# A change to a kernel

A Trainium2 kernel in Tile. Each change is traced through the code before it is run; then its result is given, and at the end why.

## The inputs

From the reference program:

~~~python
D_MODEL = 2048
BATCH = 1
SEQ = 256
DEPTH = 1
N_MIXERS = 3
N_MEM = 256
NORM_EPS = 1e-6
SSD_EXPAND = 2
SSD_INNER = SSD_EXPAND * D_MODEL
SSD_HEADDIM = 64
SSD_HEADS = SSD_INNER // SSD_HEADDIM
SSD_STATE = 128
SSD_GROUPS = 8
SSD_CONV = 4
SSD_CHUNK = 128
SSD_CONV_DIM = SSD_INNER + 2 * SSD_GROUPS * SSD_STATE
SSD_IN_DIM = SSD_INNER + SSD_CONV_DIM + 2 * SSD_HEADS
DT_MIN = 1e-3
DT_MAX = 1e-1
MLSTM_HEADS = 8
MLSTM_QK_DIM = D_MODEL // 2
MLSTM_V_DIM = D_MODEL
MLSTM_QK_HEAD = MLSTM_QK_DIM // MLSTM_HEADS
MLSTM_V_HEAD = MLSTM_V_DIM // MLSTM_HEADS
MLSTM_CHUNK = 128
MLSTM_IN_DIM = 2 * MLSTM_QK_DIM + 2 * MLSTM_V_DIM + 4 * MLSTM_HEADS
RG_WIDTH = D_MODEL
RG_BLOCKS = 8
RG_BLOCK_DIM = RG_WIDTH // RG_BLOCKS
RG_CONV = 4
RG_C = 8.0
RG_A_MIN = 0.9
RG_A_MAX = 0.999
XA_HEADS = 4
XA_HEAD_DIM = D_MODEL // XA_HEADS
FFN_DIM = 5632
FFN_CONV = 3
kernel_name = "bidir_hybrid_ssd_mlstm_rglru_trunk"
~~~

The reference program's inputs, by name, type and shape:

~~~text
x: float32 [1, 256, 2048]
mem: float32 [1, 256, 2048]
mem_norm: float32 [2048]
mix_norm: float32 [1, 2048]
xattn_norm: float32 [1, 2048]
xattn_wq: float32 [1, 2048, 2048]
xattn_wkv: float32 [1, 2048, 4096]
xattn_wo: float32 [1, 2048, 2048]
ffn_norm: float32 [1, 2048]
ffn_w_up: float32 [1, 2048, 11264]
ffn_conv_w: float32 [1, 3, 5632]
ffn_conv_b: float32 [1, 5632]
ffn_w_down: float32 [1, 5632, 2048]
ssd_w_in: float32 [1, 2048, 10368]
ssd_conv_w: float32 [1, 4, 6144]
ssd_conv_b: float32 [1, 6144]
ssd_dt_bias: float32 [1, 2, 64]
ssd_a_log: float32 [1, 2, 64]
ssd_d_skip: float32 [1, 64]
ssd_norm: float32 [1, 4096]
ssd_w_out: float32 [1, 4096, 2048]
mlstm_w_in: float32 [0, 2048, 6176]
mlstm_gate_bias: float32 [0, 4, 8]
mlstm_head_norm: float32 [0, 2048]
mlstm_w_out: float32 [0, 2048, 2048]
rglru_w_in: float32 [0, 2048, 4096]
rglru_conv_w: float32 [0, 4, 2048]
rglru_conv_b: float32 [0, 2048]
rglru_gate_w: float32 [0, 2, 8, 256, 512]
rglru_gate_b: float32 [0, 2, 8, 512]
rglru_lambda: float32 [0, 2, 2048]
rglru_w_out: float32 [0, 2048, 2048]
final_norm: float32 [2048]
~~~

## The kernel

This version passes the check below.

~~~python
from contextlib import ExitStack
import concourse.bass as bass
import concourse.tile as tile
from concourse import mybir
from concourse.masks import make_identity
from concourse._compat import with_exitstack
F32 = mybir.dt.float32
F32R = mybir.dt.float32r
AF = mybir.ActivationFunctionType
ALU = mybir.AluOpType
AX = mybir.AxisListType
P = 128
T = 256
D = 2048
INNER = 4096
GROUPS = 8
FFN = 5632
EPS = 1e-6
HEAD_SCALE = 512.0 ** -0.5
PARAM_WIDTHS = [
    ("g_mix", 16), ("g_xa", 16), ("g_ffn", 16), ("g_mem", 16), ("g_ssd", 32), ("dskip", 32),
    ("conv_w", 192), ("conv_b", 48), ("fconv_w", 132), ("fconv_b", 44), ("dt_bias", 1), ("a_log", 1),
]
PARAM_AT = {}
_at = 0
for _n, _w in PARAM_WIDTHS:
    PARAM_AT[_n] = _at
    _at += _w
NPARAM = _at
@with_exitstack
def kernel_body(
    ctx: ExitStack,
    tc: tile.TileContext,
    x: bass.AP,
    mem: bass.AP,
    params: bass.AP,
    final_norm: bass.AP,
    w_in: bass.AP,
    w_out: bass.AP,
    wq: bass.AP,
    wkv: bass.AP,
    wo: bass.AP,
    w_up: bass.AP,
    w_down: bass.AP,
    out: bass.AP,
):
    nc = tc.nc
    const = ctx.enter_context(tc.tile_pool(name="const", bufs=1))
    dram = ctx.enter_context(tc.tile_pool(name="dram", bufs=1, space=bass.MemoryType.DRAM))
    ring_raw = ctx.enter_context(tc.tile_pool(name="ring_raw", bufs=5))
    ring = ctx.enter_context(tc.tile_pool(name="ring", bufs=4))
    unit_pool = ctx.enter_context(tc.tile_pool(name="unit_pool", bufs=11))
    ps_g = ctx.enter_context(tc.tile_pool(name="ps_g", bufs=2, space=bass.MemoryType.PSUM))
    ps_m = ctx.enter_context(tc.tile_pool(name="ps_m", bufs=4, space=bass.MemoryType.PSUM))
    def sb(pool, shape, tag, dtype=F32, **kw):
        return pool.tile(shape, dtype, tag=tag, name=tag, **kw)
    def psum_g():
        return sb(ps_g, [P, 2, 512], "psg")
    def psum_m():
        return sb(ps_m, [P, 512], "psm")
    par = sb(const, [P, NPARAM], "par")
    nc.gpsimd.dma_start(out=par, in_=params)
    def pcol(name, i=0):
        c = PARAM_AT[name] + i
        return par[:, c:c + 1]
    ident = sb(const, [P, P], "ident")
    make_identity(nc, ident)
    ones = sb(const, [P, P], "ones")
    nc.gpsimd.memset(ones, 1.0)
    tri = sb(const, [P, 2, P], "tri")
    nc.gpsimd.memset(tri, 1.0)
    nc.gpsimd.affine_select(out=tri[:, 0, :], in_=tri[:, 0, :], compare_op=ALU.is_ge, fill=0.0,
                            base=0, pattern=[[1, P]], channel_multiplier=-1)
    nc.gpsimd.affine_select(out=tri[:, 1, :], in_=tri[:, 1, :], compare_op=ALU.is_ge, fill=0.0,
                            base=0, pattern=[[-1, P]], channel_multiplier=1)
    def new_unit():
        both = sb(unit_pool, [P, 4, 2, T], "unit", F32R)
        return both[:, :, 0, :], both[:, :, 1, :], both
    def split_scaled(unit, j, src, gcol):
        hi, lo, _ = unit
        nc.scalar.activation(out=hi[:, j, :], in_=src, func=AF.Identity, scale=gcol)
        nc.vector.scalar_tensor_tensor(out=lo[:, j, :], in0=src, scalar=gcol,
                                       in1=hi[:, j, :].bitcast(F32), op0=ALU.mult, op1=ALU.subtract)
    def split_plain(hi, lo, src):
        nc.scalar.copy(out=hi, in_=src)
        nc.vector.tensor_tensor(out=lo, in0=src, in1=hi.bitcast(F32), op=ALU.subtract)
    def load_raw(wv, k0, cols):
        width = sum(n for _, n in cols)
        kc = 1024 // width
        raw = sb(ring_raw, [P, kc, width], "raw")
        at = 0
        for c0, n in cols:
            nc.sync.dma_start(out=raw[:, :, at:at + n], in_=wv[:, k0:k0 + kc, c0:c0 + n])
            at += n
        return raw
    def load_weights(wv, k0, cols, raw=None):
        width = sum(n for _, n in cols)
        kc = 1024 // width
        if raw is None:
            raw = load_raw(wv, k0, cols)
        hi = sb(ring, [P, kc, width], "w_hi", F32R)
        lo = sb(ring, [P, kc, width], "w_lo", F32R)
        split_plain(hi, lo, raw)
        return hi, lo
    def kview(w):
        return w.rearrange("(kt p) n -> p kt n", p=P)
    def gemm_feat(units, wv, cols, k_first=0, first_raw=None):
        width = sum(n for _, n in cols)
        nft = width // P
        kc = 1024 // width
        nk = 4 * len(units)
        ps = psum_g()
        banks = [ps[:, b, :] for b in range((nft + 1) // 2)]
        for k0 in range(0, nk, kc):
            hi, lo = load_weights(wv, k_first + k0, cols, first_raw if k0 == 0 else None)
            for kk in range(kc):
                kt = k0 + kk
                uh = units[kt // 4][0][:, kt % 4, :]
                ul = units[kt // 4][1][:, kt % 4, :]
                for ft in range(nft):
                    dst = banks[ft // 2][:, (ft % 2) * T:(ft % 2 + 1) * T]
                    wh = hi[:, kk, ft * P:(ft + 1) * P]
                    wl = lo[:, kk, ft * P:(ft + 1) * P]
                    first = kt == 0 and ft % 2 == 0
                    last = kt == nk - 1 and (ft % 2 == 1 or ft == nft - 1)
                    nc.tensor.matmul(dst, wh, uh, start=first, stop=False, skip_group_check=True)
                    nc.tensor.matmul(dst, wh, ul, start=False, stop=False, skip_group_check=True)
                    nc.tensor.matmul(dst, wl, uh, start=False, stop=last, skip_group_check=True)
        return banks
    def gemm_feat_wide(units, wv, cols):
        nk = 4 * len(units)
        ps = psum_g()
        for k0 in range(0, nk, 4):
            hi, lo = load_weights(wv, k0, cols)
            for kk in range(4):
                kt = k0 + kk
                unit = units[kt // 4]
                for ft in range(2):
                    fs = slice(ft * P, (ft + 1) * P)
                    nc.tensor.matmul(ps[:, ft, :], hi[:, kk, fs], unit[2][:, kt % 4].rearrange("p s t -> p (s t)"),
                                     start=(kt == 0), stop=False, skip_group_check=True)
                    nc.tensor.matmul(ps[:, ft, :T], lo[:, kk, fs], unit[0][:, kt % 4, :], start=False,
                                     stop=(kt == nk - 1), skip_group_check=True)
        return ps
    def add_halves(dst, ps):
        nc.scalar.copy(out=dst, in_=ps[:, :, T:])
        nc.vector.tensor_tensor(out=dst, in0=ps[:, :, :T], in1=dst, op=ALU.add)
    def gemm_tok(units, wv, c0, k_first=0):
        nk = 4 * len(units)
        banks = [psum_m() for _ in range(2)]
        for k0 in range(0, nk, 2):
            hi, lo = load_weights(wv, k_first + k0, [(c0, 512)])
            order = [(0, 0), (0, 1), (1, 0), (1, 1)]
            if k0 == nk - 2:
                order = [(0, 0), (1, 0), (0, 1), (1, 1)]
            for kk, tt in order:
                kt = k0 + kk
                uh = units[kt // 4][0][:, kt % 4, tt * P:(tt + 1) * P]
                ul = units[kt // 4][1][:, kt % 4, tt * P:(tt + 1) * P]
                nc.tensor.matmul(banks[tt], uh, hi[:, kk, :], start=(kt == 0), stop=False)
                nc.tensor.matmul(banks[tt], uh, lo[:, kk, :], start=False, stop=False)
                nc.tensor.matmul(banks[tt], ul, hi[:, kk, :], start=False, stop=(kt == nk - 1))
        return banks
    def two(bank):
        return bank.rearrange("p (j t) -> p j t", t=T)
    def rows2(r):
        return r.unsqueeze(1).broadcast_to([P, 2, T])
    def add_square(pool, acc, src2, first):
        if first:
            nc.scalar.activation(out=acc, in_=src2, func=AF.Square)
        else:
            sq = sb(pool, [P, 2, T], "sq")
            nc.scalar.activation(out=sq, in_=src2, func=AF.Square)
            nc.vector.tensor_tensor(out=acc, in0=acc, in1=sq, op=ALU.add)
    def rsqrt_mean(pool, dst, total, n, tags=("rs_v", "rs_s")):
        shape = [dst.shape[0], dst.shape[1]]
        v = sb(pool, shape, tags[0])
        s = sb(pool, shape, tags[1])
        nc.vector.tensor_scalar(out=v, in0=total, scalar1=1.0 / n, scalar2=EPS, op0=ALU.mult, op1=ALU.add)
        nc.scalar.activation(out=s, in_=v, func=AF.Sqrt)
        nc.vector.reciprocal(out=dst, in_=s)
        nc.vector.tensor_tensor(out=v, in0=v, in1=dst, op=ALU.mult)
        nc.vector.tensor_tensor(out=v, in0=v, in1=s, op=ALU.add)
        nc.vector.tensor_scalar(out=v, in0=v, scalar1=0.5, scalar2=None, op0=ALU.mult)
        nc.vector.reciprocal(out=dst, in_=v)
    def inv_rms(pool, acc, dst, n, tags=("rs_v", "rs_s")):
        ps = psum_m()
        nc.tensor.matmul(ps[:, :T], ones, acc[:, 0, :], start=True, stop=False)
        nc.tensor.matmul(ps[:, :T], ones, acc[:, 1, :], start=False, stop=True)
        rsqrt_mean(pool, dst, ps[:, :T], n, tags)
    r_mix = sb(const, [P, T], "r_mix")
    r_ssd = sb(const, [P, T], "r_ssd")
    xT_d = sb(dram, [P, 16, T], "xT_d")
    cum_d = sb(dram, [2, P, P], "cum_d")
    ecum_d = sb(dram, [P, P], "ecum_d")
    w_in_v = kview(w_in)
    units_mix = [new_unit() for _ in range(4)]
    with tc.tile_pool(name="xin", bufs=1) as xin:
        xt = [sb(xin, [P, D], f"x{tt}") for tt in range(2)]
        dt_w = []
        for q4 in range(4):
            if q4 == 2:
                dt_w.append(load_raw(w_in_v, 0, [(10240, P)]))
            for tt in range(2):
                nc.sync.dma_start(out=xt[tt][:, q4 * 512:(q4 + 1) * 512],
                                    in_=x[tt * P:(tt + 1) * P, q4 * 512:(q4 + 1) * 512])
        ss = sb(xin, [P, 2, 4], "x_ss")
        for u in range(4):
            stage = sb(xin, [P, 4, T], "x_stage", bufs=2)
            for jj in range(2):
                ps = psum_m()
                for j in range(2):
                    kt = u * 4 + jj * 2 + j
                    for tt in range(2):
                        nc.tensor.transpose(out=ps[:, j * T + tt * P:j * T + (tt + 1) * P],
                                            in_=xt[tt][:, kt * P:(kt + 1) * P], identity=ident)
                for j in range(2):
                    split_scaled(units_mix[u], jj * 2 + j, two(ps)[:, j, :], pcol("g_mix", u * 4 + jj * 2 + j))
                nc.vector.tensor_copy(out=stage[:, jj * 2:jj * 2 + 2, :], in_=two(ps))
            nc.sync.dma_start(out=xT_d[:, u * 4:(u + 1) * 4, :], in_=stage)
        dt_bank = gemm_feat(units_mix, w_in_v, [(10240, P)], first_raw=dt_w[0])[0]
        for q4 in range(4):
            for tt in range(2):
                junk = sb(xin, [P, 512], "x_junk")
                nc.scalar.activation(out=junk, in_=xt[tt][:, q4 * 512:(q4 + 1) * 512], func=AF.Square,
                                     accum_out=ss[:, tt, q4:q4 + 1])
        tot = sb(xin, [P, 2], "x_tot")
        r_x = sb(xin, [P, 2], "r_x")
        nc.vector.tensor_reduce(out=tot, in_=ss, axis=AX.X, op=ALU.add)
        rsqrt_mean(xin, r_x, tot, D)
        ps = psum_m()
        for tt in range(2):
            rb = sb(xin, [P, P], "r_b", bufs=2)
            nc.vector.tensor_scalar(out=rb, in0=ones, scalar1=r_x[:, tt:tt + 1], scalar2=None, op0=ALU.mult)
            nc.tensor.matmul(ps[:, tt * P:(tt + 1) * P], rb, ident, start=(tt == 0), stop=(tt == 1), skip_group_check=True)
        nc.vector.tensor_copy(out=r_mix, in_=ps[:, :T])
    dt_tok = sb(const, [P, 2, P], "dt_tok")
    ldt_tok = sb(const, [P, 2, P], "ldt_tok")
    off_tok = sb(const, [P, 2, P], "off_tok")
    dx_tok = sb(const, [P, 2, 64], "dx_tok")
    units_y = []
    with tc.tile_pool(name="ssd", bufs=1) as ssd:
        acc_y = sb(ssd, [P, 2, T], "acc_y")
        room = [sb(ssd, [P, 8, T], "r"), sb(ssd, [P, 4, T], "t2", bufs=2)]
        pieces = [room[0][:, i, :] for i in range(8)] + [room[1][:, i, :] for i in range(4)]
        xr = pieces[0]
        nc.vector.tensor_tensor(out=xr, in0=dt_bank[:, :T], in1=r_mix, op=ALU.mult)
        nc.vector.tensor_scalar(out=xr, in0=xr, scalar1=pcol("dt_bias"), scalar2=None, op0=ALU.add)
        ex = pieces[1]
        nc.scalar.activation(out=ex, in_=xr, func=AF.Abs)
        nc.scalar.activation(out=ex, in_=ex, func=AF.Exp, scale=-1.0)
        w1 = pieces[2]
        nc.vector.tensor_scalar(out=w1, in0=ex, scalar1=1.0, scalar2=None, op0=ALU.add)
        lw = pieces[3]
        nc.scalar.activation(out=lw, in_=w1, func=AF.Ln)
        nc.vector.tensor_scalar(out=w1, in0=w1, scalar1=-1.0, scalar2=None, op0=ALU.add)
        eq = pieces[4]
        nc.vector.tensor_scalar(out=eq, in0=w1, scalar1=0.0, scalar2=None, op0=ALU.is_equal)
        nc.vector.tensor_tensor(out=w1, in0=w1, in1=eq, op=ALU.add)
        nc.vector.reciprocal(out=w1, in_=w1)
        nc.vector.tensor_tensor(out=lw, in0=lw, in1=w1, op=ALU.mult)
        nc.vector.tensor_tensor(out=lw, in0=lw, in1=eq, op=ALU.add)
        nc.vector.tensor_tensor(out=lw, in0=lw, in1=ex, op=ALU.mult)
        dtT = pieces[5]
        nc.vector.scalar_tensor_tensor(out=dtT, in0=xr, scalar=0.0, in1=lw, op0=ALU.max, op1=ALU.add)
        a_neg = sb(const, [P, 1], "a_neg")
        nc.scalar.activation(out=a_neg, in_=pcol("a_log"), func=AF.Exp)
        nc.vector.tensor_scalar(out=a_neg, in0=a_neg, scalar1=-1.0, scalar2=None, op0=ALU.mult)
        laT = pieces[6]
        nc.vector.tensor_scalar(out=laT, in0=dtT, scalar1=a_neg, scalar2=None, op0=ALU.mult)
        la_tok = pieces[7].rearrange("p (c l) -> p c l", l=P)
        for src, dst in ((dtT, dt_tok), (laT, la_tok)):
            ps = psum_m()
            for c in range(2):
                nc.tensor.transpose(out=ps[:, c * P:(c + 1) * P], in_=src[:, c * P:(c + 1) * P], identity=ident)
            nc.vector.tensor_copy(out=dst.rearrange("p c h -> p (c h)"), in_=ps[:, :T])
        cumT = pieces[8].rearrange("p (c l) -> p c l", l=P)
        for c in range(2):
            ps = psum_m()
            nc.tensor.matmul(ps[:, :T], la_tok[:, c, :], tri.rearrange("p d l -> p (d l)"), start=True, stop=True)
            nc.vector.tensor_copy(out=cumT[0:64, c, :], in_=ps[0:64, 0:P])
            nc.vector.tensor_copy(out=cumT[64:128, c, :], in_=ps[64:128, P:2 * P])
            nc.sync.dma_start(out=cum_d[c], in_=cumT[:, c, :])
        dec = pieces[9][:, :P]
        for c, end in ((0, P - 1), (1, 0)):
            rows = slice(c * 64, (c + 1) * 64)
            nc.vector.tensor_scalar(out=dec[rows], in0=cumT[rows, c, :], scalar1=cumT[rows, c, end:end + 1],
                                    scalar2=None, op0=ALU.subtract)
            nc.scalar.activation(out=dec[rows], in_=dec[rows], func=AF.Exp, scale=-1.0)
            nc.vector.tensor_tensor(out=dec[rows], in0=dec[rows], in1=dtT[rows, c * P:(c + 1) * P], op=ALU.mult)
        ps = psum_m()
        for c in range(2):
            nc.tensor.transpose(out=ps[:, c * P:(c + 1) * P], in_=cumT[:, c, :], identity=ident)
        nc.vector.tensor_scalar(out=ldt_tok, in0=dt_tok, scalar1=1e-37, scalar2=None, op0=ALU.max)
        nc.scalar.activation(out=ldt_tok, in_=ldt_tok, func=AF.Ln)
        nc.vector.tensor_tensor(out=off_tok.rearrange("p c h -> p (c h)"), in0=ldt_tok.rearrange("p c h -> p (c h)"),
                                in1=ps[:, :T], op=ALU.subtract)
        ecum = pieces[10][:, :P]
        for c in range(2):
            rows = slice((1 - c) * 64, (2 - c) * 64)
            nc.scalar.activation(out=ecum[rows], in_=cumT[rows, c, :], func=AF.Exp)
        nc.sync.dma_start(out=ecum_d, in_=ecum)
        ps = psum_m()
        nc.tensor.transpose(out=ps[:, :P], in_=dec, identity=ident)
        nc.vector.tensor_copy(out=dx_tok.rearrange("p c h -> p (c h)"), in_=ps[:, :P])
        def conv_silu(banks, f0s, dst):
            for b, bank in enumerate(banks):
                s = sb(ssd, [P, 2, T], "cv_s", bufs=2)
                nc.vector.tensor_tensor(out=s, in0=two(bank), in1=rows2(r_mix), op=ALU.mult)
                a = dst[:, 2 * b:2 * b + 2, :]
                for j in range(2):
                    f = f0s[2 * b + j]
                    w = lambda t: pcol("conv_w", f * 4 + t)
                    nc.scalar.activation(out=a[:, j, :], in_=s[:, j, :], func=AF.Identity, scale=w(2), bias=pcol("conv_b", f))
                    for tap, off in ((0, 2), (1, 1)):
                        nc.vector.scalar_tensor_tensor(out=a[:, j, off:], in0=s[:, j, :T - off], scalar=w(tap),
                                                       in1=a[:, j, off:], op0=ALU.mult, op1=ALU.add)
                    nc.vector.scalar_tensor_tensor(out=a[:, j, :T - 1], in0=s[:, j, 1:], scalar=w(3),
                                                   in1=a[:, j, :T - 1], op0=ALU.mult, op1=ALU.add)
                nc.scalar.activation(out=a, in_=a, func=AF.Silu)
        def project(g):
            xs = sb(ssd, [P, 4, T], "xs", bufs=2)
            conv_silu(gemm_feat(units_mix, w_in_v, [(INNER + g * 512, 512)]), [g * 4 + j for j in range(4)], xs)
            bc = sb(ssd, [P, 2, T], "bc", bufs=2)
            conv_silu(gemm_feat(units_mix, w_in_v, [(2 * INNER + g * P, P), (2 * INNER + 1024 + g * P, P)]),
                      [32 + g, 40 + g], bc)
            return xs, bc
        def project_z(g):
            sz = sb(ssd, [P, 4, T], "sz")
            for b, bank in enumerate(gemm_feat(units_mix, w_in_v, [(g * 512, 512)])):
                nc.vector.tensor_tensor(out=sz[:, 2 * b:2 * b + 2, :], in0=two(bank), in1=rows2(r_mix), op=ALU.mult)
                nc.scalar.activation(out=sz[:, 2 * b:2 * b + 2, :], in_=sz[:, 2 * b:2 * b + 2, :], func=AF.Silu)
            return sz
        ecum_v = ecum_d.rearrange("(d g j q) l -> g q d j l", d=2, g=GROUPS, q=2)
        cum_v = cum_d.rearrange("c (d g h) l -> c g d h l", d=2, g=GROUPS)
        def scan_group(g, xs, bc, sz):
            hs = slice(g * 8, (g + 1) * 8)
            er = sb(ssd, [P, 2, 4, P], "er")
            for q in range(2):
                for d in range(2):
                    nc.sync.dma_start(out=er[q * 64:(q + 1) * 64, d], in_=ecum_v[g, q, d].partition_broadcast(64))
            xs_tok = sb(ssd, [P, 2, 512], "xs_tok")
            xsd = sb(ssd, [P, 2, 512], "xsd")
            for c in range(2):
                ps = psum_m()
                for j in range(4):
                    nc.tensor.transpose(out=ps[:, j * P:(j + 1) * P], in_=xs[:, j, c * P:(c + 1) * P], identity=ident)
                nc.scalar.copy(out=xs_tok[:, c, :], in_=ps)
                nc.vector.tensor_tensor(out=xsd[:, c, :].rearrange("p (h f) -> p h f", f=64),
                                        in0=ps.rearrange("p (h f) -> p h f", f=64),
                                        in1=dx_tok[:, c, hs].unsqueeze(2).broadcast_to([P, 8, 64]), op=ALU.mult)
            b_tok = sb(ssd, [P, 2, P], "b_tok")
            ps = psum_m()
            for c in range(2):
                nc.tensor.transpose(out=ps[:, c * P:(c + 1) * P], in_=bc[:, 0, c * P:(c + 1) * P], identity=ident)
            nc.scalar.copy(out=b_tok.rearrange("p c n -> p (c n)"), in_=ps[:, :T])
            st = sb(ssd, [P, 2, 512], "st")
            for c in range(2):
                ps = psum_m()
                nc.tensor.matmul(ps, b_tok[:, c, :], xsd[:, c, :], start=True, stop=True)
                nc.scalar.copy(out=st[:, c, :], in_=ps)
            for c in range(2):
                cl = slice(c * P, (c + 1) * P)
                r = sb(ssd, [P, 2, 8, P], "r")
                nc.sync.dma_start(out=r, in_=cum_v[c, g].partition_broadcast(P))
                ps_cb = psum_m()
                nc.tensor.matmul(ps_cb[:, :P], bc[:, 0, cl], bc[:, 1, cl], start=True, stop=True)
                cb = sb(ssd, [P, 2, P], "cb")
                nc.vector.tensor_tensor(out=cb, in0=ps_cb[:, :P].unsqueeze(1).broadcast_to([P, 2, P]), in1=tri, op=ALU.mult)
                for h in range(8):
                    for d in range(2):
                        hd = d * 64 + g * 8 + h
                        nc.vector.tensor_scalar(out=r[:, d, h, :], in0=r[:, d, h, :], scalar1=off_tok[:, c, hd:hd + 1],
                                                scalar2=ldt_tok[:, c, hd:hd + 1], op0=ALU.add, op1=ALU.min)
                t2 = sb(ssd, [P, 8, P], "t2", bufs=2)
                for d in range(2):
                    nc.scalar.activation(out=r[:, d], in_=r[:, d], func=AF.Exp)
                for d in range(2):
                    nc.vector.tensor_tensor(out=r[:, d], in0=r[:, d],
                                            in1=cb[:, d:d + 1, :].broadcast_to([P, 8, P]), op=ALU.mult)
                nc.vector.tensor_tensor(out=t2, in0=r[:, 0], in1=r[:, 1], op=ALU.add)
                ps_o = psum_m()
                for j in range(4):
                    nc.tensor.matmul(ps_o[:, j * P:(j + 1) * P], st[:, 1 - c, j * P:(j + 1) * P], bc[:, 1, cl],
                                     start=(j == 0), stop=(j == 3), skip_group_check=True)
                ps_y = psum_m()
                for h in range(8):
                    dst = ps_y[(h % 2) * 64:(h % 2 + 1) * 64, (h // 2) * P:(h // 2 + 1) * P]
                    nc.tensor.matmul(dst, xs_tok[:, c, h * 64:(h + 1) * 64], t2[:, h, :],
                                     start=(h < 2), stop=(h >= 6), skip_group_check=True)
                for j in range(4):
                    nc.vector.scalar_tensor_tensor(out=xs[:, j, cl], in0=xs[:, j, cl], scalar=pcol("dskip", g * 4 + j),
                                                   in1=ps_y[:, j * P:(j + 1) * P], op0=ALU.mult, op1=ALU.add)
                yo = er[:, 1 - c]
                nc.vector.tensor_tensor(out=yo, in0=ps_o.rearrange("p (j l) -> p j l", l=P), in1=yo, op=ALU.mult)
                nc.vector.tensor_tensor(out=xs[:, :, cl], in0=xs[:, :, cl], in1=yo, op=ALU.add)
            unit = new_unit()
            for b in range(2):
                bs = slice(2 * b, 2 * b + 2)
                nc.vector.tensor_tensor(out=xs[:, bs, :], in0=xs[:, bs, :], in1=sz[:, bs, :], op=ALU.mult)
                add_square(ssd, acc_y, xs[:, bs, :], g == 0 and b == 0)
                for j in range(2 * b, 2 * b + 2):
                    split_scaled(unit, j, xs[:, j, :], pcol("g_ssd", g * 4 + j))
            units_y.append(unit)
        nxt = project(0)
        for g in range(GROUPS):
            cur = nxt
            if g + 1 < GROUPS:
                nxt = project(g + 1)
            sz = project_z(g)
            scan_group(g, *cur, sz)
        inv_rms(ssd, acc_y, r_ssd, INNER, ("cb", "b_tok"))
    def residual_units(pool, hT, units, wv, u, gname, acc_t, r=None, wide=True):
        unit = new_unit()
        banks = None if wide else gemm_feat(units, wv, [(u * 512, 512)])
        for b in range(2):
            hv = hT[:, u * 4 + 2 * b:u * 4 + 2 * b + 2, :]
            if wide:
                ps = gemm_feat_wide(units, wv, [(u * 512 + b * 256, 256)])
                if r is None:
                    nc.vector.tensor_tensor(out=hv, in0=ps[:, :, T:], in1=hv, op=ALU.add)
                    nc.vector.tensor_tensor(out=hv, in0=ps[:, :, :T], in1=hv, op=ALU.add)
                else:
                    t = sb(pool, [P, 2, T], "res_t", bufs=2)
                    add_halves(t, ps)
                    nc.vector.tensor_tensor(out=t, in0=t, in1=rows2(r), op=ALU.mult)
            else:
                t = sb(pool, [P, 2, T], "res_t", bufs=2)
                nc.vector.tensor_tensor(out=t, in0=two(banks[b]), in1=rows2(r), op=ALU.mult)
            if r is not None:
                nc.vector.tensor_tensor(out=hv, in0=t, in1=hv, op=ALU.add)
            add_square(pool, acc_t, hv, u == 0 and b == 0)
            for j in range(2 * b, 2 * b + 2):
                split_scaled(unit, j, hT[:, u * 4 + j, :], pcol(gname, u * 4 + j))
        return unit
    units_mem = [new_unit() for _ in range(4)]
    with tc.tile_pool(name="memp", bufs=1) as memp:
        mt = []
        for tt in range(2):
            m = sb(memp, [P, D], f"mem{tt}")
            nc.sync.dma_start(out=m, in_=mem[tt * P:(tt + 1) * P, :])
            ss = sb(memp, [P, 4], f"mss{tt}")
            for q4 in range(4):
                junk = sb(memp, [P, 512], "junk")
                nc.scalar.activation(out=junk, in_=m[:, q4 * 512:(q4 + 1) * 512], func=AF.Square,
                                     accum_out=ss[:, q4:q4 + 1])
            rs = sb(memp, [P, 1], f"mrs{tt}")
            tot = sb(memp, [P, 1], f"mtot{tt}")
            nc.vector.tensor_reduce(out=tot, in_=ss, axis=AX.X, op=ALU.add)
            rsqrt_mean(memp, rs, tot, D)
            nc.vector.tensor_scalar(out=m, in0=m, scalar1=rs, scalar2=None, op0=ALU.mult)
            mt.append(m)
        for u in range(4):
            for jj in range(2):
                ps = psum_m()
                for j in range(2):
                    kt = u * 4 + jj * 2 + j
                    for tt in range(2):
                        nc.tensor.transpose(out=ps[:, j * T + tt * P:j * T + (tt + 1) * P],
                                            in_=mt[tt][:, kt * P:(kt + 1) * P], identity=ident)
                for j in range(2):
                    split_scaled(units_mem[u], jj * 2 + j, two(ps)[:, j, :], pcol("g_mem", u * 4 + jj * 2 + j))
    with tc.tile_pool(name="res", bufs=1) as res:
        hT = sb(res, [P, 16, T], "hT")
        r_xa = sb(res, [P, T], "r_xa")
        r_ffn = sb(res, [P, T], "r_ffn")
        nc.sync.dma_start(out=hT, in_=xT_d)
        with tc.tile_pool(name="att", bufs=1) as att:
            w_out_v = kview(w_out)
            units_xa = []
            acc_h = sb(att, [P, 2, T], "acc_h")
            for u in range(4):
                units_xa.append(residual_units(att, hT, units_y, w_out_v, u, "g_xa", acc_h, r_ssd, wide=u >= 2))
            inv_rms(att, acc_h, r_xa, D)
            wkv_v = kview(wkv)
            wq_v = kview(wq)
            units_o = []
            r_col = sb(att, [P, 2], "r_col")
            ps = psum_m()
            for tt in range(2):
                nc.tensor.transpose(out=ps[:, tt * P:(tt + 1) * P], in_=r_xa[:, tt * P:(tt + 1) * P], identity=ident)
            nc.vector.tensor_scalar(out=r_col.unsqueeze(2), in0=ps[:, :T].rearrange("p (c l) -> p c l", l=P)[:, :, 0:1],
                                    scalar1=HEAD_SCALE, scalar2=None, op0=ALU.mult)
            def pair(tag, shape):
                return (sb(att, shape, tag + "_hi", F32R), sb(att, shape, tag + "_lo", F32R))
            def split_banks(dst, banks):
                for b, bank in enumerate(banks):
                    split_plain(dst[0][:, 2 * b:2 * b + 2, :], dst[1][:, 2 * b:2 * b + 2, :], two(bank))
                return dst
            def split_wide(dst, units, wv, c0):
                for b in range(2):
                    t = sb(att, [P, 2, T], "res_t", bufs=2)
                    add_halves(t, gemm_feat_wide(units, wv, [(c0 + b * 256, 256)]))
                    split_plain(dst[0][:, 2 * b:2 * b + 2, :], dst[1][:, 2 * b:2 * b + 2, :], t)
                return dst
            def query(hd):
                return split_wide(pair("q", [P, 4, T]), units_xa, wq_v, hd * 512)
            def key(hd):
                return split_wide(pair("k", [P, 4, T]), units_mem, wkv_v, hd * 512)
            def value(hd):
                v = pair("v", [P, 2, 512])
                for tt, bank in enumerate(gemm_tok(units_mem, wkv_v, D + hd * 512)):
                    split_plain(v[0][:, tt, :], v[1][:, tt, :], bank)
                return v
            def three(out_ap, lhsT, rhs, first, last):
                nc.tensor.matmul(out_ap, lhsT[0], rhs[0], start=first, stop=False, skip_group_check=True)
                nc.tensor.matmul(out_ap, lhsT[0], rhs[1], start=False, stop=False, skip_group_check=True)
                nc.tensor.matmul(out_ap, lhsT[1], rhs[0], start=False, stop=last, skip_group_check=True)
            def weights_of(hd, q, k):
                ps = psum_m()
                for tt in range(2):
                    for j in range(4):
                        three(two(ps)[:, tt, :], [a[:, j, tt * P:(tt + 1) * P] for a in q], [a[:, j, :] for a in k],
                              tt == 0 and j == 0, tt == 1 and j == 3)
                mx = sb(att, [P, 2], "mx")
                nc.vector.tensor_reduce(out=mx, in_=two(ps), axis=AX.X, op=ALU.max)
                nc.vector.scalar_tensor_tensor(out=mx, in0=mx, scalar=-1.0, in1=r_col, op0=ALU.mult, op1=ALU.mult)
                p_t = sb(att, [P, 2, T], "p_t")
                sm = sb(att, [P, 2], "sm")
                for tt in range(2):
                    nc.scalar.activation(out=p_t[:, tt, :], in_=two(ps)[:, tt, :], func=AF.Exp, scale=r_col[:, tt:tt + 1],
                                         bias=mx[:, tt:tt + 1], accum_out=sm[:, tt:tt + 1])
                nc.vector.reciprocal(out=sm, in_=sm)
                for tt in range(2):
                    nc.vector.tensor_scalar(out=p_t[:, tt, :], in0=p_t[:, tt, :], scalar1=sm[:, tt:tt + 1],
                                            scalar2=None, op0=ALU.mult)
                return p_t
            def attend(hd, p_t, v):
                ps = psum_m()
                for mm in range(2):
                    for tt in range(2):
                        nc.tensor.transpose(out=ps[:, mm * T + tt * P:mm * T + (tt + 1) * P],
                                            in_=p_t[:, tt, mm * P:(mm + 1) * P], identity=ident)
                pT = pair("pT", [P, 2, T])
                split_plain(pT[0], pT[1], two(ps))
                banks = []
                for b in range(2):
                    ps = psum_m()
                    for j in range(2):
                        c0 = (2 * b + j) * P
                        for mm in range(2):
                            three(two(ps)[:, j, :], [a[:, mm, c0:c0 + P] for a in v], [a[:, mm, :] for a in pT],
                                  j == 0 and mm == 0, j == 1 and mm == 1)
                    banks.append(ps)
                units_o.append(split_banks(new_unit(), banks))
            q, k, v = query(0), key(0), value(0)
            for hd in range(4):
                p_t = weights_of(hd, q, k)
                if hd < 3:
                    q = query(hd + 1)
                attend(hd, p_t, v)
                if hd < 3:
                    k, v = key(hd + 1), value(hd + 1)
            wo_v = kview(wo)
            units_ffn = []
            acc_f = sb(att, [P, 2, T], "acc_h")
            for u in range(4):
                units_ffn.append(residual_units(att, hT, units_o, wo_v, u, "g_ffn", acc_f))
            inv_rms(att, acc_f, r_ffn, D)
        with tc.tile_pool(name="ffn", bufs=1) as ffn:
            h_tok = sb(ffn, [P, 2, D], "h_tok")
            fn_bc = sb(ffn, [P, D], "fn_bc")
            nc.sync.dma_start(out=fn_bc, in_=final_norm.partition_broadcast(P))
            w_up_v = kview(w_up)
            w_down_v = kview(w_down)
            def ffn_unit(i):
                sg = sb(ffn, [P, 4, T], "sg")
                for b in range(2):
                    s = sb(ffn, [P, 2, T], "f_s", bufs=2)
                    add_halves(s, gemm_feat_wide(units_ffn, w_up_v, [(i * 512 + b * 256, 256)]))
                    nc.vector.tensor_tensor(out=s, in0=s, in1=rows2(r_ffn), op=ALU.mult)
                    a = sb(ffn, [P, 2, T], "f_a")
                    for j in range(2):
                        f = i * 4 + 2 * b + j
                        w = lambda t: pcol("fconv_w", f * 3 + t)
                        nc.scalar.activation(out=a[:, j, :], in_=s[:, j, :], func=AF.Identity, scale=w(1),
                                             bias=pcol("fconv_b", f))
                        nc.vector.scalar_tensor_tensor(out=a[:, j, 1:], in0=s[:, j, :T - 1], scalar=w(0),
                                                       in1=a[:, j, 1:], op0=ALU.mult, op1=ALU.add)
                        nc.vector.scalar_tensor_tensor(out=a[:, j, :T - 1], in0=s[:, j, 1:], scalar=w(2),
                                                       in1=a[:, j, :T - 1], op0=ALU.mult, op1=ALU.add)
                    nc.scalar.activation(out=sg[:, 2 * b:2 * b + 2, :], in_=a, func=AF.Silu)
                unit = new_unit()
                for b in range(2):
                    bs = slice(2 * b, 2 * b + 2)
                    s = sb(ffn, [P, 2, T], "f_s", bufs=2)
                    add_halves(s, gemm_feat_wide(units_ffn, w_up_v, [(FFN + i * 512 + b * 256, 256)]))
                    nc.vector.tensor_tensor(out=s, in0=s, in1=rows2(r_ffn), op=ALU.mult)
                    nc.vector.tensor_tensor(out=s, in0=s, in1=sg[:, bs, :], op=ALU.mult)
                    split_plain(unit[0][:, bs, :], unit[1][:, bs, :], s)
                return unit
            def to_tokens():
                for tt in range(2):
                    for q4 in range(4):
                        ps = psum_m()
                        for j in range(4):
                            nc.tensor.transpose(out=ps[:, j * P:(j + 1) * P],
                                                in_=hT[:, q4 * 4 + j, tt * P:(tt + 1) * P], identity=ident)
                        nc.scalar.copy(out=h_tok[:, tt, q4 * 512:(q4 + 1) * 512], in_=ps)
            units_h = []
            for i in range(6):
                units_h.append(ffn_unit(i))
                if i == 0:
                    to_tokens()
            for n in range(4):
                for tt, bank in enumerate(gemm_tok(units_h, w_down_v, n * 512)):
                    hv = h_tok[:, tt, n * 512:(n + 1) * 512]
                    nc.vector.tensor_tensor(out=hv, in0=bank, in1=hv, op=ALU.add)
            units_h = [ffn_unit(i) for i in range(6, 11)]
            fss = sb(ffn, [P, 2, 4], "fss")
            warm = sb(ffn, [P, 1], "warm")
            nc.vector.tensor_tensor(out=warm, in0=units_h[-1][1][:, 3, 0:1].bitcast(F32),
                                    in1=units_h[-1][1][:, 3, 0:1].bitcast(F32), op=ALU.mult)
            nc.scalar.activation(out=warm, in_=warm, func=AF.Sqrt)
            for n in range(4):
                ns = slice(n * 512, (n + 1) * 512)
                for tt, bank in enumerate(gemm_tok(units_h, w_down_v, n * 512, k_first=24)):
                    hv = h_tok[:, tt, ns]
                    nc.vector.tensor_tensor(out=hv, in0=bank, in1=hv, op=ALU.add)
                    junk = sb(ffn, [P, 512], "f_junk")
                    nc.scalar.activation(out=junk, in_=hv, func=AF.Square, accum_out=fss[:, tt, n:n + 1])
                    if n < 3:
                        nc.vector.tensor_tensor(out=hv, in0=hv, in1=fn_bc[:, ns], op=ALU.mult)
            for tt in range(2):
                frs = sb(ffn, [P, 1], f"frs{tt}")
                ftot = sb(ffn, [P, 1], f"ftot{tt}")
                nc.vector.tensor_reduce(out=ftot, in_=fss[:, tt, :], axis=AX.X, op=ALU.add)
                rsqrt_mean(ffn, frs, ftot, D, (f"rs_v{tt}", f"rs_s{tt}"))
                for n in range(4):
                    ns = slice(n * 512, (n + 1) * 512)
                    hv = h_tok[:, tt, ns]
                    if n == 3:
                        nc.vector.scalar_tensor_tensor(out=hv, in0=hv, scalar=frs, in1=fn_bc[:, ns],
                                                       op0=ALU.mult, op1=ALU.mult)
                    elif n == 1:
                        nc.scalar.activation(out=hv, in_=hv, func=AF.Copy, scale=frs)
                    else:
                        nc.vector.tensor_scalar(out=hv, in0=hv, scalar1=frs, scalar2=None, op0=ALU.mult)
                    nc.sync.dma_start(out=out[tt * P:(tt + 1) * P, ns], in_=hv)
def kernel(**inputs):
    import numpy as _np
    import concourse.bacc as _bacc
    import concourse.tile as _tile
    from concourse import mybir as _mybir
    from concourse.bass_utils import run_bass_kernel_spmd as _run
    def cols(a):
        return _np.asarray(a).reshape(-1, P).T
    def taps(a):
        a = _np.asarray(a)
        return a.reshape(a.shape[0], -1, P).transpose(2, 1, 0).reshape(P, -1)
    dskip = _np.broadcast_to(_np.asarray(inputs["ssd_d_skip"][0]).reshape(64, 1), (64, 64))
    params = _np.ascontiguousarray(_np.concatenate([
        cols(inputs["mix_norm"][0]), cols(inputs["xattn_norm"][0]), cols(inputs["ffn_norm"][0]),
        cols(inputs["mem_norm"]), cols(inputs["ssd_norm"][0]), cols(dskip),
        taps(inputs["ssd_conv_w"][0]), cols(inputs["ssd_conv_b"][0]),
        taps(inputs["ffn_conv_w"][0]), cols(inputs["ffn_conv_b"][0]),
        cols(inputs["ssd_dt_bias"][0]), cols(inputs["ssd_a_log"][0])], axis=1))
    feeds = [
        ("x", inputs["x"][0]), ("mem", inputs["mem"][0]), ("params", params),
        ("final_norm", inputs["final_norm"]), ("w_in", inputs["ssd_w_in"][0]), ("w_out", inputs["ssd_w_out"][0]),
        ("wq", inputs["xattn_wq"][0]), ("wkv", inputs["xattn_wkv"][0]), ("wo", inputs["xattn_wo"][0]),
        ("w_up", inputs["ffn_w_up"][0]), ("w_down", inputs["ffn_w_down"][0]),
    ]
    nc = _bacc.Bacc("TRN2", target_bir_lowering=False, num_devices=1)
    arrays, args = {}, []
    for name, a in feeds:
        a = _np.ascontiguousarray(a)
        arrays[f"in_{name}_dram"] = a
        args.append(nc.dram_tensor(f"in_{name}_dram", a.shape, _mybir.dt.from_np(a.dtype), kind="ExternalInput").ap())
    args.append(nc.dram_tensor("out_0_dram", (T, D), _mybir.dt.float32, kind="ExternalOutput").ap())
    with _tile.TileContext(nc, schedule_with_timeline_sim=True) as tc:
        kernel_body(tc, *args)
    r = _run(nc, [arrays], core_ids=[0])
    return r.results[0]["out_0_dram"].reshape(1, T, D)
~~~

## The check

Each version is built for the chip and then run in the instruction-level simulator with its race detector on. The run must end, and the outputs must be finite and agree with the reference within bounds. A version can fail by a data race, a semaphore race, a deadlock, NaN or inf, wrong values, a read of memory that it has not written, or a refusal by the build. The simulator fills memory that was never written with NaN and refuses most reads of bytes that still belong to an earlier tile. Tile gives a tile its slot at its first write; tiles of one tag take their slots in the order in which the code first writes them, while other ready work may be reordered; a deadlock over slots is found when the kernel is built.

## Change 1, to the kernel above

~~~diff
--- before.py
+++ after.py
@@ -235,7 +235,6 @@
             nc.tensor.matmul(ps[:, tt * P:(tt + 1) * P], rb, ident, start=(tt == 0), stop=(tt == 1), skip_group_check=True)
         nc.vector.tensor_copy(out=r_mix, in_=ps[:, :T])
     dt_tok = sb(const, [P, 2, P], "dt_tok")
-    ldt_tok = sb(const, [P, 2, P], "ldt_tok")
     off_tok = sb(const, [P, 2, P], "off_tok")
     dx_tok = sb(const, [P, 2, 64], "dx_tok")
     units_y = []
@@ -291,9 +290,9 @@
         ps = psum_m()
         for c in range(2):
             nc.tensor.transpose(out=ps[:, c * P:(c + 1) * P], in_=cumT[:, c, :], identity=ident)
-        nc.vector.tensor_scalar(out=ldt_tok, in0=dt_tok, scalar1=1e-37, scalar2=None, op0=ALU.max)
-        nc.scalar.activation(out=ldt_tok, in_=ldt_tok, func=AF.Ln)
-        nc.vector.tensor_tensor(out=off_tok.rearrange("p c h -> p (c h)"), in0=ldt_tok.rearrange("p c h -> p (c h)"),
+        nc.vector.tensor_scalar(out=off_tok, in0=dt_tok, scalar1=1e-37, scalar2=None, op0=ALU.max)
+        nc.scalar.activation(out=off_tok, in_=off_tok, func=AF.Ln)
+        nc.vector.tensor_tensor(out=off_tok.rearrange("p c h -> p (c h)"), in0=off_tok.rearrange("p c h -> p (c h)"),
                                 in1=ps[:, :T], op=ALU.subtract)
         ecum = pieces[10][:, :P]
         for c in range(2):
@@ -303,10 +302,11 @@
         ps = psum_m()
         nc.tensor.transpose(out=ps[:, :P], in_=dec, identity=ident)
         nc.vector.tensor_copy(out=dx_tok.rearrange("p c h -> p (c h)"), in_=ps[:, :P])
-        def conv_silu(banks, f0s, dst):
-            for b, bank in enumerate(banks):
+        def conv_silu(cols, f0s, dst):
+            for b, part in enumerate(cols):
                 s = sb(ssd, [P, 2, T], "cv_s", bufs=2)
-                nc.vector.tensor_tensor(out=s, in0=two(bank), in1=rows2(r_mix), op=ALU.mult)
+                add_halves(s, gemm_feat_wide(units_mix, w_in_v, part))
+                nc.vector.tensor_tensor(out=s, in0=s, in1=rows2(r_mix), op=ALU.mult)
                 a = dst[:, 2 * b:2 * b + 2, :]
                 for j in range(2):
                     f = f0s[2 * b + j]
@@ -320,16 +320,17 @@
                 nc.scalar.activation(out=a, in_=a, func=AF.Silu)
         def project(g):
             xs = sb(ssd, [P, 4, T], "xs", bufs=2)
-            conv_silu(gemm_feat(units_mix, w_in_v, [(INNER + g * 512, 512)]), [g * 4 + j for j in range(4)], xs)
+            conv_silu([[(INNER + g * 512 + b * 256, 256)] for b in range(2)], [g * 4 + j for j in range(4)], xs)
             bc = sb(ssd, [P, 2, T], "bc", bufs=2)
-            conv_silu(gemm_feat(units_mix, w_in_v, [(2 * INNER + g * P, P), (2 * INNER + 1024 + g * P, P)]),
-                      [32 + g, 40 + g], bc)
+            conv_silu([[(2 * INNER + g * P, P), (2 * INNER + 1024 + g * P, P)]], [32 + g, 40 + g], bc)
             return xs, bc
         def project_z(g):
             sz = sb(ssd, [P, 4, T], "sz")
-            for b, bank in enumerate(gemm_feat(units_mix, w_in_v, [(g * 512, 512)])):
-                nc.vector.tensor_tensor(out=sz[:, 2 * b:2 * b + 2, :], in0=two(bank), in1=rows2(r_mix), op=ALU.mult)
-                nc.scalar.activation(out=sz[:, 2 * b:2 * b + 2, :], in_=sz[:, 2 * b:2 * b + 2, :], func=AF.Silu)
+            for b in range(2):
+                sv = sz[:, 2 * b:2 * b + 2, :]
+                add_halves(sv, gemm_feat_wide(units_mix, w_in_v, [(g * 512 + b * 256, 256)]))
+                nc.vector.tensor_tensor(out=sv, in0=sv, in1=rows2(r_mix), op=ALU.mult)
+                nc.scalar.activation(out=sv, in_=sv, func=AF.Silu)
             return sz
         ecum_v = ecum_d.rearrange("(d g j q) l -> g q d j l", d=2, g=GROUPS, q=2)
         cum_v = cum_d.rearrange("c (d g h) l -> c g d h l", d=2, g=GROUPS)
@@ -367,17 +368,14 @@
                 nc.tensor.matmul(ps_cb[:, :P], bc[:, 0, cl], bc[:, 1, cl], start=True, stop=True)
                 cb = sb(ssd, [P, 2, P], "cb")
                 nc.vector.tensor_tensor(out=cb, in0=ps_cb[:, :P].unsqueeze(1).broadcast_to([P, 2, P]), in1=tri, op=ALU.mult)
-                for h in range(8):
-                    for d in range(2):
+                for d in range(2):
+                    for h in range(8):
                         hd = d * 64 + g * 8 + h
-                        nc.vector.tensor_scalar(out=r[:, d, h, :], in0=r[:, d, h, :], scalar1=off_tok[:, c, hd:hd + 1],
-                                                scalar2=ldt_tok[:, c, hd:hd + 1], op0=ALU.add, op1=ALU.min)
+                        nc.scalar.activation(out=r[:, d, h, :], in_=r[:, d, h, :], func=AF.Exp, bias=off_tok[:, c, hd:hd + 1])
                 t2 = sb(ssd, [P, 8, P], "t2", bufs=2)
                 for d in range(2):
-                    nc.scalar.activation(out=r[:, d], in_=r[:, d], func=AF.Exp)
-                for d in range(2):
-                    nc.vector.tensor_tensor(out=r[:, d], in0=r[:, d],
-                                            in1=cb[:, d:d + 1, :].broadcast_to([P, 8, P]), op=ALU.mult)
+                    nc.vector.scalar_tensor_tensor(out=r[:, d], in0=r[:, d], scalar=3e38,
+                                                   in1=cb[:, d:d + 1, :].broadcast_to([P, 8, P]), op0=ALU.min, op1=ALU.mult)
                 nc.vector.tensor_tensor(out=t2, in0=r[:, 0], in1=r[:, 1], op=ALU.add)
                 ps_o = psum_m()
                 for j in range(4):
~~~

### Trace

1. The hunks in order.
- Const pool: tag `ldt_tok` ([P, 2, P] fp32, 1 KiB per partition) is removed.
- Log-dt block: clamp, Ln and subtraction now all write `off_tok`, the last two in place.
- `conv_silu`: takes column lists instead of banks, and calls `gemm_feat_wide` and `add_halves` per pair of feature tiles. It touches psg slots, ring slots and `cv_s`.
- `project`: passes `[[(INNER + g*512 + b*256, 256)] ...]` and one two-part list for `bc`.
- `project_z`: two 256-wide GEMMs, with `add_halves` into `sz`.
- `scan_group`: 16 DVE add/min operations become 16 ScalarE Exp with a bias. The two whole-plane Exps go, and the mask multiply becomes `scalar_tensor_tensor` with min 3e38, then mult.

2. Does any reader of `ldt_tok` remain? Its uses were the three lines of the log block and `scalar2=ldt_tok[...]` in `scan_group`. All four sites are rewritten, so no name dangles. Const memory shrinks by 1 KiB.

3. Log block. `off_tok` is first written by `tensor_scalar(out=off_tok, in0=dt_tok, scalar1=1e-37 ... max)`, covering [P, 2, P]. Then Ln runs in place on ScalarE, and DVE computes `off_tok - ps[:, :T]`. Each reads what the previous one wrote, and Tile tracks read-after-write on the same tile, so the ScalarE/DVE hand-offs get waits. The last operation has identical input and output addresses and one PSUM input, within the one-PSUM-tensor rule in the Trainium skill's PSUM page. Result: `off[s] = ln dt[s] - cum[s]`, as before. `dt_tok` itself is unchanged.

4. Shapes in the wide GEMM. For xs, g=0, b=0: cols `[(4096, 256)]`, width 256, `kc = 1024 // 256 = 4`. `for k0 in range(0, nk, 4)` with nk = 16 gives four loads, k rows 0..3, 4..7, 8..11 and 12..15. Each `raw` is [P, 4, 256], 4 KiB per partition, the same byte size as [P, 2, 512]. For bc, `[(8192 + g*128, 128), (9216 + g*128, 128)]` has width 256 and is loaded by two DMAs at offsets 0 and 128. At g=7 the second reads 10112..10239, below the dt columns at 10240. The last xs piece, g=7, b=1, reads 4096+3584+256 = 7936..8191. z at g=7, b=1 reads 3840..4095. All ranges meet the former ones exactly.

5. Does the wide form compute the same product? Matmul one is `hi[:, kk, fs]` against `unit[2][:, kt % 4]` flattened to 512 columns: hi times unit-hi in 0..255 and hi times unit-lo in 256..511. Matmul two adds lo times unit-hi into `ps[:, ft, :T]`. `add_halves` sums both halves, so the three terms of `gemm_feat` are all present.

The start flag is set at kt=0 on `ps[:, ft, :]`. Each ft is [P, 512] fp32, which is one 2 KiB bank. At kt=0 bank 0 is started and then added to, and bank 1 likewise; neither start clears the other's bits, since the zero region is one bank. At kt=7 all matmuls add. At kt=15 the `:T` matmul stops. The T: half never gets a stop flag, but the PSUM page says that flag has no observable effect on hardware, these matmuls carry `skip_group_check=True`, and its last write is tracked as a dependency anyway.

6. PSUM slots. `psum_g` has 2 slots of 2 banks, `psum_m` 4 of 1, 8 in total and unchanged. Before `project(0)`, psg slot 0 holds `dt_bank`, whose only remaining read is `xr`. In `project(0)`: xs b=0 takes slot 1; xs b=1 takes slot 0 after the `xr` read; bc takes slot 1 after `add_halves` of xs b=0. Then `project(1)` and so on: each slot's release needs only its own `add_halves`. Those write `s` (`cv_s`, 2 bufs) or `sz`. `cv_s` slot reuse waits on the taps of two conv passes earlier, which are earlier in code. `sz` for g waits on the `sz` multiply of scan g-1, also earlier and not dependent on later psg slots. No cycle appears.

7. Bank conflict in `add_halves`: ScalarE reads `ps[:, :, T:]` of both banks, then DVE reads `ps[:, :, :T]` of the same banks. DVE's `in1=dst` is ScalarE's output, so the second cannot begin first. TensorE's next writes to that slot wait for both reads.

8. Destination aliasing: `s` is [P, 2, T] and `ps[:, :, T:]` is [P, 2, 256], so the shapes agree. `sv` is a [P, 2, T] slice of `sz`; b=0 and b=1 cover all 4. `rows2(r_mix)` then multiplies in place. Scaling after the sum is the same algebra. `units_mix` slots: the last reader of the mix units is `project_z(7)`, earlier in code than the `new_unit()` in `scan_group(7)`. That one is the 12th unit against 11 slots, and it waits only on earlier matmuls.

9. Bias operand. `off_tok[:, c, hd:hd + 1]` is [P, 1] fp32 in SBUF. For g=0 hd runs 0..7 then 64..71; for g=7, 56..63 and 120..127. Reordering d outside h changes no index. Activation computes exp(r + bias), with `r` = cum[l] broadcast by DMA to all 128 partitions. `r` is wholly written before the Exp.

10. Without the min, what does Exp receive? Forward, l ≥ s: cum[l] - cum[s] ≤ 0, so the value is at most about dt. For l < s the exponent can be positive. At an illustrative dt 0.1 and a decay of 16, 127 steps give about 200, over fp32's limit near 88.7, so Exp can return +Inf in masked cells. Next, min(Inf, 3e38) = 3e38, finite and below FLT_MAX. Then 3e38 times `cb`, and masked `cb` = ps_cb × 0.0 = ±0, so the product is ±0 rather than NaN. Is 3e38 ever multiplied by a nonzero `cb`? Only where `tri` is 1, and there the exponent is at most ln dt up to rounding. On the diagonal r + off rounds to ln dt within about 1e-5, so dropping the clamp costs a negligible relative error. d=1 mirrors this.

11. Does an intermediate Inf fail by itself? The stated condition is finite outputs; whether the simulator also objects to an Inf written by ScalarE is not shown in the printed lines. This stays an open risk.

12. `scalar_tensor_tensor` takes an SBUF in0, an immediate scalar and a broadcast SBUF in1 of shape [P, 8, P]. Input and output coincide exactly, and both start at partition 0. `t2` then adds two planes of which only the diagonal overlaps, as before. `er` reuse as `yo` and the `r` slot with bufs=1 are untouched.

13. Weighing. Indices, slots, banks and arithmetic close. The riskiest new access is the unclamped Exp, closed by `scalar=3e38 ... op0=ALU.min, op1=ALU.mult`, which acts before the zero mask. The residual risk is a finiteness check on the transient Inf. The forecast is a pass, with E as the most likely failure.

Verdict before the run: it passes the check (chance of passing: 77 in 100).

### Result

The version produced NaN or inf.

~~~text
NonfiniteError: dt.float32@r_1843_set+768:[[2048, 128], [1, 128]]_acted has 260 nonfinite elements, 1.5869140625%
~~~

## Trying a fix

Step 11's open risk is the fault, on step 10's masked +Inf. In `r_1843`, row step 2048, offset 768 is `r[:, 0, 6, :]`; 260 of 128 × 128 elements are 1.5869140625%. The check precedes the later min, so masked exponents must be lowered before the biased Exp.

~~~diff
--- before.py
+++ after.py
@@ -74,4 +74,6 @@
     nc.gpsimd.affine_select(out=tri[:, 1, :], in_=tri[:, 1, :], compare_op=ALU.is_ge, fill=0.0,
                             base=0, pattern=[[-1, P]], channel_multiplier=1)
+    neg = sb(const, [P, 2, P], "neg")
+    nc.vector.tensor_scalar(out=neg, in0=tri, scalar1=-1.0, scalar2=1e30, op0=ALU.add, op1=ALU.mult)
     def new_unit():
         both = sb(unit_pool, [P, 4, 2, T], "unit", F32R)
@@ -370,4 +372,6 @@
                 nc.vector.tensor_tensor(out=cb, in0=ps_cb[:, :P].unsqueeze(1).broadcast_to([P, 2, P]), in1=tri, op=ALU.mult)
                 for d in range(2):
+                    nc.vector.tensor_tensor(out=r[:, d], in0=r[:, d],
+                                            in1=neg[:, d:d + 1, :].broadcast_to([P, 8, P]), op=ALU.add)
                     for h in range(8):
                         hd = d * 64 + g * 8 + h
~~~

Where `tri` is 1, `neg` is 0 and `r` keeps its value; elsewhere the finite -1e30 makes Exp return 0. Kept exponents stay near or below ln dt, so nothing overflows. `neg` takes 1 KiB per partition, exactly what `ldt_tok` freed. Biased Exps and the later min stay. The remaining risk is a fault hidden behind this first stop, such as slots or values in the wide projections; steps 4 to 8 support them. Chance of passing: 90 in 100.

The patched version passed the check.

The run confirms that keeping masked exponents low before the biased Exp removes the fault, and that no other fault showed behind it; the patched version was not run on a chip. This cures the fault and keeps the move of the bias to ScalarE. In exchange, each chunk gains two whole-plane DVE adds, which cover as many elements as the 16 removed add/min operations did, and `neg` takes back the 1 KiB. With masked Exps at 0, `scalar=3e38` with `op0=ALU.min` no longer bounds anything; no run tested its removal.

## Why change 1 failed

The rule comes from the message: an Inf in an activation's own output fails the check, whatever later operations make of it. Before the change, `scalar2=ldt_tok[...]` with `op1=ALU.min` held the argument to ln dt ahead of Exp, in the masked cells too. By the code's arithmetic a chip would likely be unharmed (not run): the later min turns +Inf into 3e38, and the mask's zero makes it 0.

The trace in hindsight. Step 10 had the arithmetic, and step 11 read the check too narrowly. It took "The stated condition is finite outputs" and left a check on intermediates open. The check also lists "NaN or inf" among the ways a version fails, without limiting it to the outputs.

Step 13 named the transient Inf as the residual risk but called the unclamped Exp closed by the min after it, which makes the final result finite but not the Exp's output. The old line, with `op0=ALU.add, op1=ALU.min` ahead of the Exp, showed where the bound had stood. The size of the example's exponent was assumed rather than drawn from the inputs, yet it was of the right kind. The recounted ranges, banks and unit slots of steps 4 to 8 stand, and the patched version passed with them unchanged.

To carry over. When a change moves a bound from before an Exp to after it, evaluate the Exp's own output in the cells masked later; this check fails on an Inf there even if a later min and a zero mask remove it.
